# A change to a kernel

A Trainium2 kernel in raw Bass. Each change is traced through the code before it is run; then its result is given, and at the end why.

## The inputs

From the reference program:

~~~python
D_MODEL = 2048
BATCH = 1
SEQ = 256
DEPTH = 2
CHUNK = 64
Q_BLOCK = 128
N_A = DEPTH // 2
N_B = DEPTH - N_A
PLE_DIM = 256
RMS_EPS = 1e-6
NEG_INF = -1e30
SB_HEAD_DIM = 128
SB_HEADS = D_MODEL // SB_HEAD_DIM
SB_WIDTH = SB_HEADS * SB_HEAD_DIM
QK_NOPE_DIM = 128
QK_ROPE_DIM = 64
V_HEAD_DIM = 128
MLA_HEADS = D_MODEL // V_HEAD_DIM
Q_LORA_RANK = D_MODEL // 4
KV_LORA_RANK = D_MODEL // 4
MLA_WIDTH = MLA_HEADS * V_HEAD_DIM
QK_HEAD_DIM = QK_NOPE_DIM + QK_ROPE_DIM
ROPE_THETA = 10000.0
DEPTH_2 = 1
N_META = 16
MIX_WIDTH = D_MODEL
GLA_WIDTH = MIX_WIDTH // 2
POOL_WIDTH = MIX_WIDTH - GLA_WIDTH
GLA_HEADS = 4
GLA_DV = GLA_WIDTH // GLA_HEADS
GLA_DK = GLA_DV // 2
GLA_KW = GLA_HEADS * GLA_DK
GATE_RANK = 16
GATE_TAU = 16.0
POOL_WINDOWS = (2, 4, 8, 16)
POOL_GROUPS = len(POOL_WINDOWS)
POOL_GC = POOL_WIDTH // POOL_GROUPS
D_FF = 4 * D_MODEL
EPS = 1e-6
D_IN = 2 * GLA_KW + 2 * GLA_WIDTH + GATE_RANK + POOL_WIDTH
_drawn_inputs = setup_inputs
def setup_inputs(seed=0):
    out = dict(first_inputs(seed))
    for name, value in second_inputs(seed + 1).items():
        if name != "x":
            out[name + "_2"] = value
    return out
def setup_inputs(seed=0):
    import zlib
    import numpy as np
    out = dict(_drawn_inputs(seed))
    spreads = {}
    factors = {'norm1_w_2': 5.315,
     'gate_b_2': 6.104,
     'gla_norm_w_2': 8.0,
     'norm2_w_2': 14.298,
     'final_norm_w_2': 7.708,
     'pool_scale_2': 3.217}
    for name, (base, spread) in spreads.items():
        noise = np.random.default_rng([zlib.crc32(name.encode()), seed]).standard_normal(out[name].shape)
        drawn = base * np.exp(spread * noise) if base else spread * noise
        out[name] = __import__('jax').numpy.asarray(drawn.astype(out[name].dtype))
    for name, factor in factors.items():
        out[name] = (out[name] * factor).astype(out[name].dtype)
    return out
~~~

## The kernel

This version passes the check below. Parts that the changes do not touch are left out, as marked.

~~~python
from contextlib import ExitStack
import numpy as np
import concourse.bass as bass
from concourse import mybir
F32 = mybir.dt.float32
F32R = mybir.dt.float32r
ALU = mybir.AluOpType
ACT = mybir.ActivationFunctionType
AX = mybir.AxisListType.X
P = 128
SEQ = 256
TT = SEQ // P
D = 2048
KT = D // P
CH = 512
NCH = D // CH
QT = CH // P
# ... lines 18 to 21 left out
ROPE = 64
LORA = 512
LK = LORA // P
QHEAD = HD + ROPE
CHUNK = 64
META = 16
GLA_H = 4
DK = 128
DV = 256
GKW = GLA_H * DK
GRANK = 16
# ... lines 33 to 38 left out
FLIPPED = [("x1", 3), ("x3", 3), ("x5", 3)]
MOVED = [(name, c) for name, cs in (("ogA", [2]), ("x1", [3]), ("x2", [0, 1, 2]), ("x3", [3]), ("x4", [0, 1, 2]), ("x5", [0, 1, 2, 3])) for c in cs]
# ... lines 41 to 45 left out
LEN = SEQ + META
# ... lines 47 to 76 left out
def join(*hooks):
    return {u: [f for h in hooks for f in h.get(u, [])] for u in sorted({u for h in hooks for u in h})}
# ... lines 79 to 82 left out
def constants():
# ... lines 84 to 86 left out
    two = lambda a: np.concatenate([np.repeat(a[i * P:(i + 1) * P, None, :], 2, 1).reshape(P, ROPE) for i in range(TT)], 1)
    same = s // CHUNK == t // CHUNK
# ... lines 89 to 101 left out
    where, at = {}, 0
# ... lines 103 to 106 left out
def build(nc, w, const, out):
    S, units = plan()
    table, where = constants()
    ctx = ExitStack()
    with ctx:
        place = [(nc.sbuf_base + 63) // 64 * 64]
        def region(nbytes):
            at = place[0]
# ... lines 115 to 117 left out
        def sb(name, shape, dt, at):
            return nc.alloc_sbuf_tensor_at(name, shape, dt, offset=at)
        KB = 1024
# ... lines 121 to 129 left out
        p_at = region(8 * KB)
        r4 = region(9 * KB + 512)
        both = sb("both", [P, 2, KT, SEQ], F32R, r0)
# ... lines 133 to 136 left out
        bhi = sb("bhi", [P, KT, SEQ], F32R, r1)
        blo = sb("blo", [P, KT, SEQ], F32R, r1 + 16 * KB)
# ... lines 139 to 156 left out
        mov_at = region(4 * KB)
# ... lines 158 to 191 left out
        kT = sb("kT", [P, GLA_H, LEN], F32, r0 + 24 * KB)
        kvM = sb("kvM", [P, DK + DV], F32, r0 + 29 * KB)
        vT = sb("vT", [P, 2 * GLA_H, LEN], F32, nat_at)
# ... lines 195 to 198 left out
        gwT = sb("gwT", [P, KT, 2 * GRANK], F32R, r4)
        graw = sb("graw", [P, KT, GRANK], F32, r4 + 3 * KB)
# ... lines 201 to 204 left out
        logg = sb("logg", [P, TT, GKW], F32, r2 + 8 * KB)
        loggM = sb("loggM", [P, GKW], F32, r2 + 12 * KB)
        msc = sb("msc", [P, GKW], F32, r2 + 14 * KB)
        yhi, ylo = ahi[:, 8:, :], alo[:, 8:, :]
        put = [sb(f"put{g}", [P, 2, LEN], F32, p_at + g * 2 * LEN * 4 if g < 3 else r4 + 4608) for g in range(4)]
        run = [sb(f"run{i}", [P, 2, LEN], F32, r4 + i * 2 * LEN * 4) for i in range(2)]
# ... lines 211 to 213 left out
        glrT = sb("glrT", [P, LEN], F32, r4 + 4608)
        diag = sb("diag", [P, TT, P], F32, r4 + 5696)
# ... lines 216 to 221 stand in the diff
        ssqM = sb("ssqM", [P, 4], F32, st_at + 768)
        ssumM = sb("ssumM", [P, 1], F32, st_at + 800)
# ... lines 224 to 228 left out
        def const_of(name, rows=P):
            a, n = where[name]
            return tab[0:rows, a:a + n]
# ... lines 232 to 236 left out
        def sem(name):
            if name not in sems:
                sems[name] = ctx.enter_context(nc.semaphore(name))
            return sems[name]
# ... lines 241 to 245 left out
        x_done = sem("x_done")
# ... lines 247 to 301 left out
        YAT = (0, 1, 0, 1)
# ... lines 303 to 310 left out
        def _(sp):
            def load(s, j, uu, r=0):
                u = s.u0 + j * s.units + uu if isinstance(j, int) else s.u0 + uu
                if u >= RING or not isinstance(r, int):
                    sp.wait_ge(lo_done, u - RING + 1 + r)
                dst = raw[:, u % RING, 0:s.kt * s.cols].rearrange("p (k n) -> p k n", k=s.kt)
                sp.dma_start(dst, unit_source(s, j, uu)).then_inc(raw_full[u % RING], 16)
# ... lines 318 to 322 left out
            sp.dma_start(tab[:, 0:P], const[:, 0:P]).then_inc(sem("ident_in"), 16)
            def norm_rows(name, i, key, n, done):
                src = w[name] if i is None else w[name][i]
                sp.dma_start(gains[GC[key]:GC[key] + n, 0:P], src.rearrange("(a b) -> a b", b=P)).then_inc(sem(done), 16)
            norm_rows("norm_pre", 0, "pre0", 16, "pre0_rows_in")
            rows = [("norm_pre", 1, "pre1", 16), ("kv_norm", None, "kv", 16),
# ... lines 329 to 331 left out
            for uu in range(s.units):
                if uu == 0:
                    c = slice(0, 2 * P)
                    sp.dma_start(x[:, :, c], x_rows(w["x"][0])[:, :, c]).then_inc(sem("x_first_in"), 16)
                if uu == NCH + 2:
                    for l in range(2):
                        sp.dma_start(psrc[:, l], x_rows(w["p"][l, 0])).then_inc(sem(f"p_in{l}"), 16)
                load(s, 0, uu)
                if uu < NCH:
                    c = slice(uu * CH if uu else 2 * P, (uu + 1) * CH)
                    sp.dma_start(x[:, :, c], x_rows(w["x"][0])[:, :, c]).then_inc(sem(f"x_in{uu}"), 16)
            for name, i, key, n in rows:
                norm_rows(name, i, key, n, "gain_rows_in")
            sp.dma_start(tab[:, P:], const[:, P:]).then_inc(sem("tab_in"), 16)
# ... lines 346 to 352 left out
            sp.wait_ge(sem("attA_o"), HEADS // 2)
            sp.dma_start(gains[:, :], w["norm_post"][0:1, :].to_broadcast((P, D))).then_inc(sem("post_in0"), 16)
# ... lines 355 to 358 left out
            for c in range(SLOTS):
                for query, uu in slot_units(c):
                    sp.wait_ge(lo_done, u - RING + 1)
# ... lines 362 to 366 left out
                    sp.dma_start(raw[:, u % RING, 0:2 * cols].rearrange("p (k n) -> p k n", k=2),
# ... lines 368 to 370 left out
            sp.wait_ge(sem("attB_o"), HEADS // 2)
            sp.dma_start(gains[:, :], w["norm_post"][1:2, :].to_broadcast((P, D))).then_inc(sem("post_in1"), 16)
# ... lines 373 to 375 left out
            sp.wait_ge(evac_dve, S["out_b"].c0 + 4)
            sp.dma_start(metax[0:META, :], w["meta_tokens_2"]).then_inc(sem("meta_in"), 16)
            latents = w["w_in_2"][0, :, V0 + 2 * GLA_H * DV:V0 + 2 * GLA_H * DV + GRANK].rearrange("(k p) n -> p k n", p=P)
            for j in (1, 2):
                stage("gate1", j, j + 1)
                half = slice((j - 1) * (KT // 2), j * (KT // 2))
                sp.dma_start(graw[:, half, :], latents[:, half, :]).then_inc(sem("latents_in"), 16)
# ... lines 383 to 391 stand in the diff
            sp.dma_start(gains[:, :], w["final_norm_w_2"].rearrange("(a b) -> a b", a=1).to_broadcast((P, D))).then_inc(sem("final_in"), 16)
            stage("out2")
            for b in range(DFF // D):
                stage(f"up{b}")
                stage(f"down{b}")
            for t in range(TT):
                for name, done, j in (("final_dve", 1, 2), ("final_act", 1, 0), ("final_dve", 2, 3), ("final_act", 2, 1)):
                    sp.wait_ge(sem(name), 2 * t + done)
                    c = slice(j * CH, (j + 1) * CH)
                    sp.dma_start(out[0, t * P:(t + 1) * P, c], nat[:, t, c]).then_inc(sem("stored"), 16)
            sp.wait_ge(sem("stored"), 16 * TT * NCH)
        @block.tensor
        def _(pe):
# ... lines 405 to 419 left out
            def operands(name, uu):
                if name == "mixed" and uu >= 4:
                    pe.wait_ge(sem("pool_split"), uu - 3)
                elif (name, uu // 2) in MOVED:
                    pe.wait_ge(sem("split_lo"), MOVED.index((name, uu // 2)) + 1)
# ... lines 425 to 453 left out
            def ready(name, f):
# ... lines 455 to 457 left out
                elif name in X_DONE:
                    pe.wait_ge(x_done, X_DONE[name] + j + 1)
# ... lines 460 to 599 left out
            for j in range(4):
                hooks = attention_of(3 + j)
                if j == 3:
                    hooks = join(hooks, {6: [lambda: pe.wait_ge(sem("attA_o"), HEADS // 2)]}, turns("ogA", OG_EARLY))
# ... lines 604 to 657 left out
            def query_unit(u, uu, banks):
                pe.wait_ge(lo_done, u + 1)
                slot, last = u % RING, uu == S["uq"].units - 1
                for k in range(2):
                    kt, end = 2 * uu + k, last and k == 1
                    for w_, moving, n in ((whi, cqT[:, kt, :, :].rearrange("p i t -> p (i t)"), 2 * SEQ), (wlo, cqhi[:, kt, :], SEQ)):
                        for i, o in enumerate(banks):
                            at = k * 2 * QHEAD + i * P
# ... lines 666 to 743 left out
            def latents():
# ... lines 745 to 747 left out
                for kt in range(KT):
                    pe.matmul(xb[0][0:2 * GRANK, 0:LEN], gwT[:, kt, :], lhi[:, kt, :], start=kt == 0, stop=False)
                    mm = pe.matmul(xb[0][0:2 * GRANK, 0:LEN], gwT[:, kt, :], llo[:, kt, :], start=False, stop=kt == KT - 1)
# ... lines 751 to 763 stand in the diff
                    for t in range(TT):
                        at = (h % 2) * SEQ + t * P
                        mm = pe.matmul(tp[h // 2][:, at:at + P], logg[:, t, h * DK:(h + 1) * DK], const_of("gla_causal"), start=True, stop=True)
                    if h % 2:
                        mm.then_inc(sem("G"), 1)
            def sums_to_end():
                for h in range(GLA_H):
                    if h % 2 == 0:
                        pe.wait_ge(sem("eG"), 3 * (h // 2 + 1))
                    for t in range(TT):
                        at = (h % 2) * SEQ + t * P
                        mm = pe.matmul(tp[h // 2][:, at:at + P], logg[:, t, h * DK:(h + 1) * DK], const_of("gla_after"), start=True, stop=True)
# ... lines 776 to 796 left out
            def columns(name, j, hooks={}):
                s = S[name]
                c = s.c0 + j
                pe.wait_ge(evac_act, c - 1)
                pe.wait_ge(evac_dve, c - 1)
                if name == "pu" and j == 1:
                    pe.wait_ge(sem("metas_out"), 1)
                for uu in range(s.units):
                    for hook in hooks.get(uu, []):
                        hook()
                    u = s.u0 + j * s.units + uu
                    slot, first, last = u % RING, uu == 0, uu == s.units - 1
                    pe.wait_ge(lo_done, u + 1)
                    for k in range(s.kt):
                        kt = uu * s.kt + k
                        for i in range(2):
                            o, wc = acc[c % 2][i][:, 0:LEN], slice(k * PGC + i * P, k * PGC + (i + 1) * P)
                            pe.matmul(o, whi[:, slot, wc], lhi[:, kt, :], start=first and k == 0, stop=False)
                            pe.matmul(o, whi[:, slot, wc], llo[:, kt, :], start=False, stop=False)
                            mm = pe.matmul(o, wlo[:, slot, wc], lhi[:, kt, :], start=False, stop=last and k == s.kt - 1)
# ... lines 817 to 823 stand in the diff
            columns("v2", 2, {2: [lambda h=h: turn_values(h) for h in range(2)]})
            columns("v2", 3, {2: [lambda: turn_values(2)]})
            def head_in(h):
                dk, dv = slice(h * DK, (h + 1) * DK), slice(h * DV, (h + 1) * DV)
# ... lines 828 to 838 left out
                if h == 0:
                    evacuated(S["v2"].c0 + 3)
                    for i, o in enumerate(meta_out):
                        rows = slice(i * 2 * META, i * 2 * META + META)
                        mm = pe.matmul(o, kvM[rows, 0:DK], kvM[rows, DK:], start=True, stop=True)
# ... lines 844 to 890 left out
            def up(q, j):
# ... lines 892 to 897 left out
                elif j == 1:
                    pe.wait_ge(tp_done, b[0])
                    pe.wait_ge(sem("norm_ssum"), NORMS.index("norm2") + 1)
# ... lines 901 to 959 left out
        def _(act):
            ptr = [0]
            def split_to(target, r=0):
                for u in range(ptr[0], target):
# ... lines 964 to 973 left out
                    elif g is None:
                        act.activation(whi[:, u % RING, 0:n], raw[:, u % RING, 0:n], ACT.Copy).then_inc(hi_done, 1)
# ... lines 976 to 1010 left out
            def bands_moved(name, c, q, par):
                if q == 0:
                    act.wait_ge(sem("flipped"), FLIPPED.index((name, c)) + 1)
                    if MOVED.index((name, c)):
                        act.wait_ge(sem("split_lo"), MOVED.index((name, c)))
                blocks = stg[:, par].rearrange("p t (f j b) -> p t f j b", f=QT, j=P // BLK)
                for i in range(P // BLK):
                    m = act.activation(mov[q * BLK:(q + 1) * BLK, :, i], blocks[i * BLK:(i + 1) * BLK, :, :, q, :], ACT.Copy)
                m.then_inc(sem("moved"), 1)
            def hi_moved(name, c, dst, gain=None):
                act.wait_ge(sem("moved"), P // BLK * (MOVED.index((name, c)) + 1))
                src = mov[:, :].rearrange("p t i f b -> p f (t i) b")
                to = dst[:, QT * c:QT * (c + 1), :].rearrange("p f (i b) -> p f i b", b=BLK)
                if gain is None:
                    m = act.activation(to, src, ACT.Copy)
                else:
                    for k in range(QT):
                        g = gain + QT * c + k
                        m = act.activation(to[:, k], src[:, k], ACT.Copy, scale=gcol[:, g:g + 1])
                m.then_inc(sem("split_hi"), 1)
# ... lines 1031 to 1039 left out
            def sqrt_of(norm, n=TT, width=D):
                act.wait_ge(sem("norm_ssum"), NORMS.index(norm) + 1)
# ... lines 1042 to 1048 left out
            for f in range(3):
                hi_batch("x0", f, mhi, GC["pre0"])
                if f == 0:
                    act.wait_ge(raw_full[0], raw_count(0))
                    for k, done in enumerate((sem("first_hi"), hi_done)):
                        c = slice(k * CH, (k + 1) * CH)
                        act.activation(whi[:, 0, c], raw[:, 0, c], ACT.Copy).then_inc(done, 1)
# ... lines 1056 to 1059 left out
            for uu in range(1, s.units):
                if uu < 6:
                    hi_batch("x0", uu + 2, mhi, GC["pre0"])
                else:
                    n = BATCH["p", uu - 6][0]
                    act.wait_ge(tp_full, n + 1)
                    act.activation(phi[:, uu - 6], tp[n % 2][:, :].rearrange("p (i t) -> p i t", i=2), ACT.Copy).then_inc(tp_hi, 1)
# ... lines 1067 to 1072 left out
            def qk_chunk(q, i=None):
                r = 0 if i is None else i * (2 * s.units)
                along(s, q, r=r)
                for ct in range(QT):
# ... lines 1077 to 1081 left out
                    at = QT * q + ct if i is None else QT * q + ct + i * 8
# ... lines 1083 to 1085 left out
                act.activation(warm[:, 0:1], eps_col, ACT.Copy).then_inc(evac_act, 1)
# ... lines 1087 to 1102 left out
            def softplus_hi(c):
# ... lines 1104 to 1106 left out
                act.activation(tAhi[:, :, :], tA[:, :, :], ACT.Copy).then_inc(sem("attA_hi"), 1)
# ... lines 1108 to 1129 left out
            for i, name in enumerate(("suffix", "ones")):
                act.activation(sums_of[:, i, :], const_of(name), ACT.Copy).then_inc(sem("suffix_rounded"), 1)
# ... lines 1132 to 1140 left out
            for j in range(4):
                along(s, j, join(attention_of(3 + j), his("ogA", bhi, None, OG_EARLY) if j == 3 else {}))
# ... lines 1143 to 1146 left out
            def meta_in():
# ... lines 1148 to 1155 left out
                act.activation(lhi[:, :, 0:META], scaledM[:, :, :], ACT.Copy).then_inc(tp_hi, 1)
                act.wait_ge(sem("latents_in"), 32)
                act.activation(gwT[:, :, 0:GRANK], graw[:, :, :], ACT.Copy).then_inc(sem("latents_hi"), 1)
            def meta_root():
                act.wait_ge(sem("metan_ssum"), 1)
                act.activation(rootM[0:META, :], ssumM[0:META, :], ACT.Sqrt, scale=1.0 / D, bias=eps[0:META, 0:1]).then_inc(sem("metan_root"), 1)
            def og_hi(y):
                hooks = {}
# ... lines 1164 to 1170 stand in the diff
                for j in range(4):
                    p = (s.c0 + j) % 2
                    along(s, j, join(his(y, bhi, None, OG_LATE[y]), og_hi(y)) if j == 0 else {})
# ... lines 1174 to 1186 left out
                for j in range(4):
                    p = (s.c0 + j) % 2
                    split_to(s.u0 + j + 4)
                    if j % 2:
                        for f in (j - 1, j):
                            hi_batch(x1, f, ahi if layer else bhi)
# ... lines 1193 to 1197 left out
                for j in range(4):
                    c, p = s.c0 + j, (s.c0 + j) % 2
                    def last_squares(j=j):
                        act.wait_ge(x_done, 8 * layer + 4 + j)
# ... lines 1202 to 1209 left out
            def x_norm(layer, norms, junk=None):
                act.wait_ge(x_done, 8 * layer + 8)
# ... lines 1212 to 1248 left out
            def values_out(name, j, at, hooks={}):
# ... lines 1250 to 1252 left out
                act.activation(vB[:, 0, at * CH:(at + 1) * CH], acc[(s.c0 + j) % 2][0][:, :], ACT.Copy).then_inc(evac_act, 1)
# ... lines 1254 to 1260 left out
            def queries_swapped(j):
                act.wait_ge(evac_dve, q_chunk_at(j) + 1)
                half = ROPE // 2
                for i in range(4):
                    to, at = i * half, (i ^ 1) * half
                    m = act.activation(qswap[to:to + half, :], qrope[at:at + half, :], ACT.Copy)
                m.then_inc(sem("q_swapped"), 1)
            def queries_hi(j):
# ... lines 1269 to 1271 left out
                for i in range(2):
                    rows = slice(i * ROPE, (i + 1) * ROPE)
# ... lines 1274 to 1283 left out
            for c in range(SLOTS):
                for query, uu in slot_units(c):
                    if uu % 4 == 3:
                        if c:
                            act.wait_ge(sem("attB_out"), c)
                        for i in range(2):
                            act.wait_ge(sem("attB_t"), 2 * c + i + 1)
                            act.activation(pB[:, i, :], acc[0][i][:, 0:3 * P], ACT.Copy).then_inc(sem("attB_pt"), 1)
# ... lines 1292 to 1315 left out
                act.wait_ge(sem("norm1_rs"), 1)
            s = S["q2"]
            along(s, 0, join(his("x4", x4hi, GC["norm1"], LAST), {5: [queries_norm]}))
# ... lines 1319 to 1324 stand in the diff
                    act.wait_ge(sem("graw"), t + 1)
                    act.activation(soft[t], (tp[0], tp[1], xb[1])[t][0:(P if t < TT else META), :], ACT.Abs).then_inc(sem("lg"), 1)
            def gate_exp():
# ... lines 1328 to 1330 left out
            def gate_log():
# ... lines 1332 to 1334 left out
            def exps_from_start():
                for f in range(2):
                    heads, sums = slice(2 * f, 2 * f + 2), tp[f][:, :].rearrange("p (i t) -> p i t", i=2)
# ... lines 1338 to 1349 left out
                               ACT.Exp, scale=1.0 / TAU).then_inc(sem("eG"), 1)
            def columns(name, j, dst, hooks={}):
                s = S[name]
# ... lines 1353 to 1360 stand in the diff
                act.wait_ge(sem("gla_out"), h + 1)
                act.activation(nat[:, :, h * DV:(h + 1) * DV], tp[1][:, :].rearrange("p (t d) -> p t d", t=TT), ACT.Copy).then_inc(sem("gla_o"), 1)
                if h == 0:
# ... lines 1364 to 1374 left out
            for j, hooks in enumerate(({}, {1: [lambda: head_out(0)], 3: [lambda: head_out(1)]},
                                       {1: [lambda: head_out(2)], 3: [lambda: head_out(3)]}, {1: [heads_root]})):
                columns("pu", j, put[j][:, 0, :], hooks)
            def hi_pooled(g):
                act.wait_ge(sem("pooled_y"), g + 1)
                act.activation(yhi[:, 2 * g:2 * g + 2, :], run[YAT[g]][:, :, META:], ACT.Copy).then_inc(sem("pooled_hi"), 1)
# ... lines 1381 to 1404 left out
            def hi_pool(j, g):
# ... lines 1406 to 1410 left out
                act.activation(ahi[:, kt:kt + 2, :], zP[j][:, 2 * g:2 * g + 2, :], ACT.Copy).then_inc(sem("pool_hi"), 1)
            def added(s, j):
# ... lines 1413 to 1415 left out
                act.activation(stg[:, p, 0, :], acc[p][0][:, :], ACT.Copy).then_inc(evac_act, 1)
# ... lines 1417 to 1427 left out
            def up_hi(n, i):
                act.wait_ge(sem("up_h"), 2 * n + i + 1)
                kt = 4 * (n % 4) + 2 * i
                act.activation(ahi[:, kt:kt + 2, :], zT[:, n % 2, 2 * i:2 * i + 2, :], ACT.Copy).then_inc(sem("mlp_hi"), 1)
            def up_his(n):
                return {1: [lambda: up_hi(n, 0), lambda: up_hi(n, 1)]}
            for q in range(DFF // D):
                s = S[f"up{q}"]
                for j in range(4):
# ... lines 1437 to 1441 left out
                    if not q and not j:
                        act.wait_ge(sem("squares"), sq[0])
                        act.activation(warm[:, 0:1], eps_col, ACT.Copy).then_inc(sem("norm2_squares"), 1)
# ... lines 1445 to 1448 left out
                    for ct, bk in enumerate(up_banks(q, j)):
# ... lines 1450 to 1453 left out
                        act.activation(zT[:, n % 2, ct, :], bk[:, SEQ:2 * SEQ], ACT.Copy).then_inc(sem("up_half"), 1)
# ... lines 1455 to 1474 left out
        def _(dve):
            ptr = [0]
            def split_to(target, r=0):
                for u in range(ptr[0], target):
# ... lines 1479 to 1486 left out
                    elif g is None:
                        dve.tensor_tensor(wlo[:, u % RING, 0:n], raw[:, u % RING, 0:n], whi[:, u % RING, 0:n].bitcast(F32),
                                          ALU.subtract).then_inc(lo_done, 1)
# ... lines 1490 to 1511 left out
            def lo_batch(name, f, hi, lo, gain=None):
                n, k = BATCH[name, f]
                dve.wait_ge(tp_hi, k + 1)
                tiles = slice(2 * f, 2 * f + 2)
                if gain is None:
                    m = dve.tensor_tensor(lo[:, tiles, :], bank(n), hi[:, tiles, :].bitcast(F32), ALU.subtract)
                else:
                    for i in range(2):
                        g = gain(f, i) if callable(gain) else gain + 2 * f + i
                        m = dve.scalar_tensor_tensor(out=lo[:, 2 * f + i, :], in0=bank(n)[:, i, :], scalar=gcol[:, g:g + 1],
                                                     in1=hi[:, 2 * f + i, :].bitcast(F32), op0=ALU.mult, op1=ALU.subtract)
                m.then_inc(tp_done, 1)
            def flipped(src, c, par):
                for t in range(TT):
                    m = dve.transpose(stg[:, par, t, :], src[:, t, c * CH:(c + 1) * CH])
# ... lines 1527 to 1532 stand in the diff
                    m = dve.transpose(mov[q * BLK:(q + 1) * BLK, :, i],
                                      src[i * BLK:(i + 1) * BLK, :, c * CH:(c + 1) * CH].rearrange("p t (f j b) -> p t f j b", f=QT, j=P // BLK)[:, :, :, q, :])
                m.then_inc(sem("moved"), 1)
            def moves(name, c):
                return {1 + q: [lambda q=q: blocks_turned(name, c, q)] for q in range(P // BLK)}
            def lo_moved(name, c, hi, lo, gain=None):
                dve.wait_ge(sem("split_hi"), MOVED.index((name, c)) + 1)
                src = mov[:, :].rearrange("p t i f b -> p f (t i) b")
                from_hi, to = (a[:, QT * c:QT * (c + 1), :].rearrange("p f (i b) -> p f i b", b=BLK) for a in (hi, lo))
                if gain is None:
                    m = dve.tensor_tensor(to, src, from_hi.bitcast(F32), ALU.subtract)
                else:
                    for k in range(QT):
                        g = gain + QT * c + k
                        m = dve.scalar_tensor_tensor(out=to[:, k], in0=src[:, k], scalar=gcol[:, g:g + 1], in1=from_hi[:, k].bitcast(F32),
                                                     op0=ALU.mult, op1=ALU.subtract)
                m.then_inc(sem("split_lo"), 1)
# ... lines 1550 to 1558 left out
            def inverse_root(norm):
                dve.wait_ge(sem("norm_root"), NORMS.index(norm) + 1)
# ... lines 1561 to 1574 left out
            for f in range(3):
                lo_batch("x0", f, mhi, mlo, GC["pre0"])
                if f == 0:
                    for k, (ready, done) in enumerate(((sem("first_hi"), sem("first_lo")), (hi_done, lo_done))):
                        c = slice(k * CH, (k + 1) * CH)
                        dve.wait_ge(ready, 1)
                        dve.tensor_tensor(wlo[:, 0, c], raw[:, 0, c], whi[:, 0, c].bitcast(F32), ALU.subtract).then_inc(done, 1)
# ... lines 1582 to 1584 left out
            for uu in range(1, s.units):
                if uu < 6:
                    lo_batch("x0", uu + 2, mhi, mlo, GC["pre0"])
                else:
                    n, k = BATCH["p", uu - 6]
                    dve.wait_ge(tp_hi, k + 1)
                    dve.tensor_tensor(plo[:, uu - 6], bank(n), phi[:, uu - 6].bitcast(F32), ALU.subtract).then_inc(tp_done, 1)
# ... lines 1592 to 1600 left out
            def qk_scaled(q, i=None):
                dve.wait_ge(evac_dve, q + 1 if i is None else q + 1 + i * 2)
                at = QT * q if i is None else QT * q + i * 8
# ... lines 1604 to 1610 left out
            def qk_chunk(q, i=None):
                r = 0 if i is None else i * (2 * s.units)
                along(s, q, {6: [rs_row_out]} if q == 1 else {3: [lambda: qk_scaled(q - 1, i)]} if q else {}, r)
                for ct in range(QT):
                    n = QT * q + ct + 1
                    dve.wait_ge(sem("qk_lo_out"), n if i is None else n + i * 8)
                    at = QT * q + ct if i is None else QT * q + ct + i * 8
# ... lines 1618 to 1639 left out
            def softplus_lo(c):
                dve.wait_ge(sem("attA_hi"), c + 1)
                dve.tensor_tensor(tAlo[:, :, :], tA[:, :, :], tAhi[:, :, :].bitcast(F32), ALU.subtract).then_inc(sem("attA_lo"), 1)
# ... lines 1643 to 1679 left out
            for j in range(4):
                along(s, j, ahead=softplus_of(3 + j), hooks=join(attention_of(3 + j), join(los("ogA", bhi, blo, None, OG_EARLY),
                                                                             {2 * q + 1: [lambda q=q: blocks_turned("ogA", 2, q)] for q in range(P // BLK)}) if j == 3 else {}))
                gated(s.c0 + j, (s.c0 + j) % 2, j, sem("attA_o"), 2 * (j + 1))
            rsM = rs[0:META, 7, 0:1]
            def meta_in():
# ... lines 1686 to 1690 left out
                dve.tensor_tensor(llo[:, :, 0:META], scaledM[:, :, :], lhi[:, :, 0:META].bitcast(F32), ALU.subtract).then_inc(tp_done, 1)
                dve.wait_ge(sem("latents_hi"), 1)
                dve.tensor_tensor(gwT[:, :, GRANK:], graw[:, :, :], gwT[:, :, 0:GRANK].bitcast(F32), ALU.subtract).then_inc(sem("latents_lo"), 1)
# ... lines 1694 to 1698 left out
                dve.reciprocal(rsM, rootM[0:META, :]).then_inc(sem("metan_rs"), 1)
            def og_lo(y):
                hooks = {}
# ... lines 1702 to 1708 stand in the diff
                for j in range(4):
                    p = (s.c0 + j) % 2
                    along(s, j, join(los(y, bhi, blo, None, OG_LATE[y]), og_lo(y)) if j == 0 else {})
# ... lines 1712 to 1714 left out
                    cols = slice(j * CH, (j + 1) * CH)
# ... lines 1716 to 1724 left out
                for j in range(4):
                    cols = slice(j * CH, (j + 1) * CH)
                    for t, done in enumerate((evac_dve, x_done)):
# ... lines 1728 to 1733 left out
                dve.wait_ge(x_done, 8 * layer + 4)
                flipped(x, 3, 1)
                s = S[f"gate{layer}"]
                for j in range(4):
# ... lines 1738 to 1748 left out
                    dve.tensor_tensor(x[:, :, cols], x[:, :, cols], pp[:, :, cols], ALU.add).then_inc(x_done, 1)
# ... lines 1750 to 1790 left out
            def k_rope_out():
# ... lines 1792 to 1795 left out
                for i in range(2):
                    rows = slice(i * ROPE, (i + 1) * ROPE)
# ... lines 1798 to 1817 left out
            def values_out(name, j, at, hooks={}):
# ... lines 1819 to 1821 left out
                dve.tensor_copy(vB[:, 1, at * CH:(at + 1) * CH], acc[(s.c0 + j) % 2][1][:, :]).then_inc(evac_dve, 1)
# ... lines 1823 to 1834 left out
            def queries_lo(j):
                dve.wait_ge(sem("q_hi"), j + 1)
                for i in range(2):
                    rows, to = slice(i * ROPE, (i + 1) * ROPE), slice((1 - i) * ROPE, (2 - i) * ROPE)
# ... lines 1839 to 1869 left out
            for c in range(SLOTS):
                more = c + 1 < SLOTS
                scores_out(c)
                for k, (query, uu) in enumerate(slot_units(c)):
# ... lines 1874 to 1882 left out
                    if not more and k == 2:
                        for f in range(2):
                            lo_batch("ogB", f, bhi, blo)
# ... lines 1886 to 1896 left out
            def rs_out():
                n = BATCH["rsb", 0][0]
                dve.wait_ge(tp_full, n + 1)
                dve.tensor_copy(rsB[:, :], tp[n % 2][:, 0:LEN]).then_inc(tp_done, 1)
            s = S["q2"]
            along(s, 0, join(los("x4", x4hi, x4lo, GC["norm1"], LAST), {5: [queries_norm], 7: [rs_out]}))
            ended(s, 0)
# ... lines 1904 to 1913 stand in the diff
                    soft = stg[:, 1, t, :] if t < TT else msc[0:META, :]
                    dst = logg[:, t, :] if t < TT else loggM[0:META, :]
                    dve.wait_ge(sem("lg"), 2 * (TT + 1) + t + 1)
                    dve.scalar_tensor_tensor(out=dst, in0=src, scalar=0.0, in1=soft, op0=ALU.min, op1=ALU.subtract).then_inc(sem("logg"), 1)
            def columns(name, j, first, second, done, hooks={}):
                s = S[name]
                c = s.c0 + j
                along(s, j, hooks)
                ended(s, j)
                dve.tensor_tensor(second, acc[c % 2][1][:, 0:LEN], rsB[:, :], ALU.mult).then_inc(evac_dve, 1)
                if done is not None:
                    dve.wait_ge(evac_act, c + 1)
                    dve.tensor_tensor(first, first, rsB[:, :], ALU.mult).then_inc(done, 1)
            def keys_from_start():
                dve.wait_ge(sem("kT"), 2)
                dve.wait_ge(evac_dve, S["k2"].c0 + 2)
                dve.wait_ge(sem("eG"), 6)
                dve.tensor_tensor(kTc[:, :, :], kTc[:, :, :], kT[:, :, META:], ALU.mult).then_inc(sem("kinv"), 1)
            def keys_to_end():
                dve.wait_ge(sem("eG"), 9)
                dve.tensor_tensor(kendT[:, :, :], kendT[:, :, :], kT[:, :, META:], ALU.mult).then_inc(sem("kend"), 1)
                dve.wait_ge(sem("meta_zero"), 1)
                dve.tensor_tensor(mT[:, 0, :, 0:META], kT[:, :, 0:META], eM[:, :, :], ALU.mult).then_inc(sem("kend"), 1)
            def decayed_queries_out(f):
                dve.wait_ge(sem("q_zero"), 1)
                n = BATCH["qdec", f][0]
                dve.wait_ge(tp_full, n + 1)
                heads = slice(2 * f, 2 * f + 2)
                src = tp[n % 2][:, :].rearrange("p (i t q) -> p i t q", i=2, t=TT)
                decayed = eG[:, heads, :].rearrange("p i (t q) -> p i t q", t=TT)
                for half in range(2):
                    q = slice(half * CHUNK, (half + 1) * CHUNK)
# ... lines 1946 to 1948 left out
            def turned_out(name, f, dst):
                n = BATCH[name, f][0]
                dve.wait_ge(tp_full, n + 1)
                dve.tensor_copy(dst, tp[n % 2][:, 0:dst.shape[-1] * (TT if len(dst.shape) > 2 else 1)].rearrange("p (t d) -> p t d", t=TT)
# ... lines 1953 to 1960 stand in the diff
                                       {2: [lambda h=h: values_turned(h) for h in range(2)]}, {2: [lambda: values_turned(2)]})):
                columns("v2", j, vT[:, 2 * j, :], vT[:, 2 * j + 1, :], sem("vT"), hooks)
            dve.wait_ge(sem("vT"), GLA_H)
# ... lines 1964 to 2005 left out
            def pooled(g):
# ... lines 2007 to 2009 left out
                at, lo, i = u, 0, 1 - (YAT[g] + g) % 2
                for n in range(g + 1):
# ... lines 2012 to 2015 left out
                    at = run[i]
                dve.scalar_tensor_tensor(out=at[:, :, META:], in0=at[:, :, META:], scalar=1.0 / WINDOWS[g], in1=u[:, :, META:],
                                         op0=ALU.mult, op1=ALU.subtract).then_inc(sem("pooled_y"), 1)
            def lo_pooled(g):
                dve.wait_ge(sem("pooled_hi"), g + 1)
                dve.tensor_tensor(ylo[:, 2 * g:2 * g + 2, :], run[YAT[g]][:, :, META:], yhi[:, 2 * g:2 * g + 2, :].bitcast(F32),
                                  ALU.subtract).then_inc(sem("pooled_lo"), 1)
# ... lines 2023 to 2048 left out
            def lo_pool(j, g):
                dve.wait_ge(sem("pool_hi"), 2 * j + g + 1)
                kt = 8 + 4 * j + 2 * g
                dve.tensor_tensor(alo[:, kt:kt + 2, :], zP[j][:, 2 * g:2 * g + 2, :], ahi[:, kt:kt + 2, :].bitcast(F32),
                                  ALU.subtract).then_inc(sem("pool_split"), 1)
# ... lines 2054 to 2066 left out
            def up_lo(n, i):
                dve.wait_ge(sem("mlp_hi"), 2 * n + i + 1)
                kt = 4 * (n % 4) + 2 * i
                dve.tensor_tensor(alo[:, kt:kt + 2, :], zT[:, n % 2, 2 * i:2 * i + 2, :], ahi[:, kt:kt + 2, :].bitcast(F32),
                                  ALU.subtract).then_inc(sem("mlp_lo"), 1)
# ... lines 2072 to 2131 left out
                                         op0=ALU.mult, op1=ALU.mult).then_inc(sem("final_dve"), 1)
        @block.gpsimd
        def _(pool):
# ... lines 2135 to 2143 stand in the diff
                pool.wait_ge(sem("gla_clip"), h + 1)
                pool.tensor_tensor(sc[:, :, :], sc[:, :, :], const_of("gla_causal")[:, None, :].to_broadcast((P, TT, P)), ALU.mult).then_inc(sem("gla_sc"), 1)
_INS = ["x", "p", "norm_pre", "norm_post", "w_in_a", "w_out_a", "w_in_b", "q_latent_norm", "w_uq", "w_out_b", "kv_norm",
        "w_dkv", "kv_latent_norm", "w_uk", "w_uv", "w_ple_proj", "w_ple_gate", "meta_tokens_2", "norm1_w_2", "w_in_2",
        "gate_w2_2", "gate_b_2", "gla_norm_w_2", "pool_w_2", "pool_scale_2", "w_out_2", "norm2_w_2", "mlp_w1_2",
# ... lines 2149 to 2167 left out
~~~

## The check

Each version is built for the chip and then run in the instruction-level simulator with its race detector on. The run must end, and the outputs must be finite and agree with the reference within bounds. A version can fail by a data race, a semaphore race, a deadlock, NaN or inf, wrong values, a read of memory that it has not written, or a refusal by the build. The simulator fills memory that was never written with NaN and refuses most reads of bytes that still belong to an earlier tile. The race detector takes semaphore waits and drains, with what follows from them, as order. Queue order serves between TensorE's matmuls and transposes, except in the row-tile case below; on another engine it does not order a compute instruction's write after an earlier compute instruction's read, whatever the distance. It also counts as data races, when nothing orders them, two engines on one PSUM bank and 32-partition quadrant, reads included; two matmuls from different row tiles of one tiling mode into one bank and quadrant; and two Pool instructions in which different Q7 cores both read or both write the same 16 partitions, the cores being counted from each operand's start partition. A wait on an engine's compute instruction covers its earlier compute instructions. Most reads of SBUF or PSUM bytes last written under another tensor's name are refused, padding included.

## Change 1, to the kernel above

~~~diff
--- before.py
+++ after.py
@@ -216,6 +216,9 @@
         diagM = sb("diagM", [P, META], F32, r4 + 6720)
         rsB = sb("rsB", [P, LEN], F32, r4 + 6784)
         gw2 = sb("gw2", [P, GKW], F32, mov_at)
+        gw2lo = sb("gw2lo", [P, GKW], F32R, mov_at)
+        gw2hi = sb("gw2hi", [P, GKW], F32R, mov_at + 2 * KB)
+        glrS = sb("glrS", [P, LEN], F32R, p_at + 6 * LEN * 4)
         decay = sb("decay", [P, GLA_H, 4], F32, r2 + 7 * KB)
         sc = sb("sc", [P, TT, P], F32, r4 + 8 * KB)
         scaledM = sb("scaledM", [P, KT, META], F32, r4 + 8 * KB)
@@ -383,9 +386,9 @@
             stage("gate1", 3)
             stage("q2")
             sp.wait_ge(x_done, 16)
-            for i in range(2):
+            for i in range(4):
                 sp.dma_start(gw2[i * GRANK:(i + 1) * GRANK, :], w["gate_w2_2"][0]).then_inc(sem("gate_in"), 16)
-            sp.dma_start(gw2[2 * GRANK:2 * GRANK + 1, :], w["gate_b_2"]).then_inc(sem("gate_in"), 16)
+            sp.dma_start(gw2[4 * GRANK:4 * GRANK + 1, :], w["gate_b_2"]).then_inc(sem("gate_in"), 16)
             for name in ("k2", "v2", "pu", "r2", "pool"):
                 stage(name)
             sp.wait_ge(sem("gla_rs"), 1)
@@ -751,13 +754,15 @@
                 mm.then_inc(sem("latents"), 1)
             def gate_logits():
                 pe.wait_ge(tp_done, b[0])
-                pe.wait_ge(sem("gate_in"), 48)
-                pe.wait_ge(sem("latents_out"), 1)
-                rows = slice(0, 2 * GRANK + 1)
+                pe.wait_ge(sem("gate_split"), 2)
+                pe.wait_ge(sem("latents_split"), 2)
+                pe.wait_ge(sem("latents_one"), 1)
+                rows = slice(0, 4 * GRANK + 1)
                 for t in range(TT + 1):
                     n, at = (P, META + t * P) if t < TT else (META, 0)
                     o = (tp[0], tp[1], xb[1])[t]
-                    pe.matmul(o[0:n, :], glrT[rows, at:at + n], gw2[rows, :], start=True, stop=True).then_inc(sem("graw"), 1)
+                    pe.matmul(o[0:n, :], glrS[rows, at:at + n], gw2hi[rows, :], start=True, stop=False)
+                    pe.matmul(o[0:n, :], glrS[rows, at:at + n], gw2lo[rows, :], start=False, stop=True).then_inc(sem("graw"), 1)
             def sums_from_start():
                 pe.wait_ge(sem("logg"), 3)
                 for h in range(GLA_H):
@@ -817,7 +822,7 @@
                     mm.then_inc(unit_used, 1)
             product(S["q2"], 0, x4hi, x4lo, need="x4", hooks=join(turns("x4", LAST), {7: [turn_rs]}))
             latents()
-            columns("k2", 0, {1: [gate_logits]})
+            columns("k2", 0, {2: [gate_logits]})
             columns("k2", 1, {3: [sums_from_start]})
             columns("v2", 0, {2: [sums_to_end]})
             columns("v2", 1, {1: [lambda f=f: turn_decayed_queries(f) for f in range(2)], 3: [lambda t=t: turn_keys(t) for t in range(TT)]})
@@ -1164,7 +1169,7 @@
                 if (y, 2) in MOVED:
                     hooks = join(hooks, {1: [lambda: hi_moved(y, 2, bhi)]})
                 if (y, 3) in FLIPPED:
-                    hooks = join(hooks, {1 + 2 * q: [lambda q=q: bands_moved(y, 3, q, 1)] for q in range(2)}, {4: [lambda: hi_moved(y, 3, bhi)]})
+                    hooks = join(hooks, {(2 + q if (y, 2) in MOVED else 1 + 2 * q): [lambda q=q: bands_moved(y, 3, q, 1)] for q in range(2)}, {4: [lambda: hi_moved(y, 3, bhi)]})
                 return hooks
             def post(layer, y, x1, x2, gain, norms):
                 s = S[f"out_{'ab'[layer]}"]
@@ -1319,6 +1324,13 @@
             ended(s, 0)
             act.wait_ge(evac_dve, s.c0)
             scaled(stg[:, 0, 0, :], acc[s.c0 % 2][0][:, :], "norm1", 0).then_inc(evac_act, 1)
+            def gate_hi():
+                act.wait_ge(sem("gate_in"), 80)
+                rows = slice(0, 4 * GRANK + 1)
+                act.activation(gw2hi[rows, :], gw2[rows, :], ACT.Copy).then_inc(sem("gate_split"), 1)
+            def latents_hi():
+                act.wait_ge(sem("latents_out"), 1)
+                act.activation(glrS[0:2 * GRANK, :], glrT[0:2 * GRANK, :], ACT.Copy).then_inc(sem("latents_split"), 1)
             soft = [stg[:, 1, t, :] for t in range(TT)] + [msc[0:META, :]]
             def gate_abs():
                 for t in range(TT + 1):
@@ -1353,8 +1365,8 @@
                 along(s, j, hooks)
                 ended(s, j)
                 act.activation(dst, acc[(s.c0 + j) % 2][0][:, 0:LEN], ACT.Copy).then_inc(evac_act, 1)
-            columns("k2", 0, kT[:, 0, :], {1: [gate_abs], 2: [gate_exp], 3: [gate_log]})
-            columns("k2", 1, kT[:, 2, :], {3: [exps_from_start]})
+            columns("k2", 0, kT[:, 0, :], {0: [gate_hi], 1: [latents_hi], 2: [gate_abs], 3: [gate_exp]})
+            columns("k2", 1, kT[:, 2, :], {0: [gate_log], 3: [exps_from_start]})
             for j, hooks in enumerate(({2: [exps_to_end]}, {}, {}, {})):
                 columns("v2", j, vT[:, 2 * j, :], hooks)
             def head_out(h):
@@ -1527,6 +1539,8 @@
                 m.then_inc(sem("flipped"), 1)
             def blocks_turned(name, c, q):
                 src = nat if name.startswith("og") else x
+                if (name, c) in FLIPPED and MOVED.index((name, c)):
+                    dve.wait_ge(sem("split_lo"), MOVED.index((name, c)))
                 if q == 0:
                     dve.wait_ge(x_done if name in ("x2", "x4") else evac_dve, {"ogA": S["g"].c0 + 1, "x2": 5, "x4": 13, "x5": S["out2"].c0 + 1}[name] + c)
                 for i in range(P // BLK):
@@ -1702,7 +1716,7 @@
                 if (y, 2) in MOVED:
                     hooks = join(hooks, {1: [lambda: lo_moved(y, 2, bhi, blo)]})
                 if (y, 3) in FLIPPED:
-                    hooks = join(hooks, {2 * q - 3: [lambda q=q: blocks_turned(y, 3, q)] for q in (2, 3)}, {4: [lambda: lo_moved(y, 3, bhi, blo)]})
+                    hooks = join(hooks, {(q if (y, 2) in MOVED else 2 * q - 3): [lambda q=q: blocks_turned(y, 3, q)] for q in (2, 3)}, {4: [lambda: lo_moved(y, 3, bhi, blo)]})
                 return hooks
             def post(layer, y, x1, x2, gain, norms):
                 s = S[f"out_{'ab'[layer]}"]
@@ -1904,10 +1918,16 @@
             scaled(stg[:, 0, 1, :], acc[s.c0 % 2][1][:, :], "norm1", 1).then_inc(evac_dve, 1)
             def latents_out():
                 dve.wait_ge(sem("latents"), 1)
-                dve.wait_ge(sem("latents_one"), 1)
                 dve.wait_ge(tp_done, BATCH["rsb", 0][0] + 1)
                 rows = slice(0, 2 * GRANK)
                 dve.tensor_tensor(glrT[rows, :], xb[0][rows, 0:LEN], rsB[rows, :], ALU.mult).then_inc(sem("latents_out"), 1)
+            def latents_split():
+                dve.wait_ge(sem("gate_split"), 1)
+                rows = slice(0, 4 * GRANK + 1)
+                dve.tensor_tensor(gw2lo[rows, :], gw2[rows, :], gw2hi[rows, :].bitcast(F32), ALU.subtract).then_inc(sem("gate_split"), 1)
+                dve.wait_ge(sem("latents_split"), 1)
+                rows = slice(0, 2 * GRANK)
+                dve.tensor_tensor(glrS[2 * GRANK:4 * GRANK, :], glrT[rows, :], glrS[rows, :].bitcast(F32), ALU.subtract).then_inc(sem("latents_split"), 1)
             def log_gates():
                 for t in range(TT + 1):
                     src = (tp[0], tp[1], xb[1][0:META, :])[t][:, :]
@@ -1953,8 +1973,8 @@
                                 if len(dst.shape) > 2 else tp[n % 2][:, 0:dst.shape[-1]]).then_inc(tp_done, 1)
             def values_turned(h):
                 turned_out("vT", h, vC[:, :, h * DV:(h + 1) * DV])
-            columns("k2", 0, kT[:, 0, :], kT[:, 1, :], sem("kT"), {0: [latents_out]})
-            columns("k2", 1, kT[:, 2, :], kT[:, 3, :], sem("kT"), {0: [log_gates]})
+            columns("k2", 0, kT[:, 0, :], kT[:, 1, :], sem("kT"), {0: [latents_out], 1: [latents_split]})
+            columns("k2", 1, kT[:, 2, :], kT[:, 3, :], sem("kT"), {1: [log_gates]})
             for j, hooks in enumerate(({1: [keys_from_start], 3: [keys_to_end]},
                                        {1: [lambda f=f: decayed_queries_out(f) for f in range(2)],
                                         3: [lambda t=t: turned_out("kend", t, kend[:, t, :]) for t in range(TT)]},
@@ -2135,9 +2155,9 @@
             pool.wait_ge(sem("attA_o"), HEADS // 2)
             pool.memset(krlo[:, :, :].bitcast(F32), 0.0).then_inc(sem("kr_zero"), 1)
             pool.wait_ge(sem("attB_o"), SLOTS)
-            pool.memset(glrT[2 * GRANK:2 * GRANK + 1, :], 1.0).then_inc(sem("latents_one"), 1)
+            pool.wait_ge(x_done, 16)
+            pool.memset(glrS[4 * GRANK:4 * GRANK + 1, :].bitcast(F32), 1.0).then_inc(sem("latents_one"), 1)
             pool.wait_ge(sem("latents_one"), 1)
-            pool.wait_ge(x_done, 16)
             pool.memset(q4[:, :, :, :, :], 0.0).then_inc(sem("q_zero"), 1)
             pool.memset(mT[:, :, :, :], 0.0).then_inc(sem("meta_zero"), 1)
             for h in range(GLA_H):
~~~

### Trace

1. Hunks in order.
 - Buffers: `gw2lo` (F32R) on `mov_at`, the bytes of `gw2`; `gw2hi` at `mov_at + 2 * KB`; `glrS` at `p_at + 6 * LEN * 4`.
 - SP: four weight copies instead of two, bias row 32 becomes 64, `gate_in` reaches 80.
 - PE `gate_logits`: K goes from 33 to 65, two F32R matmuls per bank, waits on `gate_split`, `latents_split`, `latents_one`; its hook moves from 1 to 2.
 - ACT: the `og_hi` hook index; new `gate_hi`, `latents_hi`; gate hooks shift.
 - DVE: a `split_lo` wait in `blocks_turned`; the `og_lo` index; `latents_out` loses its `latents_one` wait; new `latents_split`; `log_gates` moves to hook 1.
 - Pool: the ones row moves to `glrS`, after `x_done` 16.

2. Space. `gw2` takes 512*4 = 2048 bytes, so `gw2hi` covers 2048..4095 of the 4096-byte `region(4 * KB)`. LEN = 272, so `glrS` starts at 6528 and ends at 7616, inside `p_at`'s 8192. `put0` to `put2` end at 3*2176 = 6528, so they abut it. Other tenants of `p_at` are in lines left out. No region grows.

3. Does the gate DMA overwrite `mov` while x4 is being split? SP still issues it after `stage("q2")` and `x_done` 16. The earlier DMA wrote rows 0..32 of the first 2 KB; `lo_moved` reads all 128 partitions and both t halves in each instruction. The new rows 33..64 therefore meet the same reading instructions, already ordered against the old rows. `gw2hi` is written only after `act.wait_ge(sem("gate_in"), 80)`, which follows that DMA; 5 DMAs * 16 = 80, and only the full count is awaited, as the Trainium skill requires for DMA completion.

4. Can `gw2lo` be written over `gw2`? The subtract reads `gw2` and writes the same addresses element for element, with no shift. The Trainium skill's warning about overlapping operands concerns a partial overlap in two-port modes, and an fp32 `tensor_tensor` has none of those. ACT's read of `gw2` finishes before it through `dve.wait_ge(sem("gate_split"), 1)`. Nothing reads the bytes as `gw2` afterwards, and PE reads them as `gw2lo`, the name that wrote them.

5. Coverage of `glrS`. Rows 0..31 are written by ACT, 32..63 by DVE, 64 by Pool, each over all 272 columns. PE reads rows 0..64, columns 16..143, 144..271, then 0..15. `gw2hi` and `gw2lo` are written on rows 0..64, filled by four 16-row copies and the bias row. No unwritten byte is read.

6. Arithmetic. `glrT` rows 0..15 and 16..31 are the products with `gwT`'s rounded and residual halves, so two copies of the weight sum them. Rows 32..63 are the rounding residuals of those rows, again against two copies. Row 64 is one times the bias. The first matmul uses the rounded weight, the second its residual, so together they give (hi + lo)(whi + wlo) + bias. The first has start=True and each output has its own bank, so the second accumulates correctly. `graw` rises only on the second. K = 65 is within 128 and N = 512 fits a bank.

7. Operand legality. The residual subtract has both SBUF inputs at partition 0 and its output at 32, so the inputs share a quadrant. A shifted output has a printed precedent in `queries_lo`'s `rows, to`. Pool's memset starts at partition 64, through the F32 view as `krlo` does; 1.0 survives rounding.

8. Is DVE's read of `glrT` after its own write ordered? DVE writes and raises `latents_out`; ACT waits for that, copies, raises `latents_split` to 1; DVE waits for 1 before subtracting, then raises it to 2. `gate_split` has the same ACT-then-DVE order. PE waits for 2 on both, and for `latents_one` 1, so each threshold has one meaning.

9. Did removing DVE's `latents_one` wait uncover anything? The row it guarded is no longer in `glrT`; Pool no longer touches that buffer. DVE writes only after PE's `latents`, which lies past `out_b`, gate1 and q2. On `glrS`, Pool now waits for `x_done` 16, and ACT's write reaches the same point through `latents_out`. Later, `put[3]` covers `glrT`'s bytes in pu; ACT gets there only past `graw`, which PE raises after DVE's subtract.

10. Could the hooks deadlock? ACT k2/0 hook 0 needs SP alone. DVE hook 0 needs PE's `latents`, issued before k2. ACT hook 1 needs DVE hook 0; DVE hook 1 needs ACT hooks 0 and 1. PE at unit 2 needs DVE hook 1 and the splits of units 0 and 1. ACT hook 2 (`gate_abs`) needs PE hook 2, the same offset as the former 1 and 1. In k2/1, ACT logs at hook 0, DVE reads `lg` 7 to 9 at hook 1, PE waits for `logg` 3 at unit 3, ACT exponentiates at hook 3. There is no cycle; the body of `along` is left out, but the relative distances do not tighten.

11. PSUM. The gates hold tp[0], tp[1] and xb[1] until `log_gates`. The next printed writer of tp, `sums_from_start`, waits for `logg` 3. DVE's reads begin at `lg` 7, after all three ACT absolute values, so ACT and DVE do not meet in a bank.

12. The `og` hooks. `FLIPPED` holds only x1, x3 and x5 with chunk 3, and y is a name beginning with `og` by the helper's use, so `(y, 3) in FLIPPED` is false and both index changes are inert.

13. Can the new `split_lo` wait block DVE on itself? For x1, x3 and x5 at chunk 3 the indices are 1, 5 and 12, so it asks for `lo_moved` of ogA 2, x2 2 and x5 2. DVE itself raises those. Were one later in its order, the turn would already destroy `mov` before the split read it, giving wrong values before the change. ACT's `bands_moved` waits for the same count.

14. Weighing. No certain or possible fault followed from the printed lines. The riskiest new access is `glrS` in the tail of `p_at`; its ordering rests on `pool.wait_ge(x_done, 16)` and the `latents_out` chain, with the hidden tenants of `p_at` as residual risk. The expected result is a pass.

Verdict before the run: it passes the check (chance of passing: 80 in 100).

### Result

The version passed the check. It also gave the right result on a Trainium2 chip.

## Why change 1 passed

A near version failed with a data race:

~~~text
RaceCondition: Serialization hazard (Pool instruction with Q7 core 0 writing SBUF partitions 64-79 then Pool instruction with Q7 core 4 writing SBUF partitions 64-79): the earlier instruction is Pool instruction #6 and engine Pool is only synchronized with Pool instructions through #5 when the current instruction issues; two Q7 cores both reading, or both writing, the same 16 SBUF partitions at the same time can corrupt data and hang the Pool engine (seen on trn2 hardware). Make the Pool engine wait for the earlier instruction's completion before it issues the current one.
Earlier instruction:
[cut]
~~~

From that version to this one:

~~~diff
--- before.py
+++ after.py
@@ -2158,4 +2158,5 @@
             pool.wait_ge(x_done, 16)
             pool.memset(glrS[4 * GRANK:4 * GRANK + 1, :].bitcast(F32), 1.0).then_inc(sem("latents_one"), 1)
+            pool.wait_ge(sem("latents_one"), 1)
             pool.memset(q4[:, :, :, :, :], 0.0).then_inc(sem("q_zero"), 1)
             pool.memset(mT[:, :, :, :], 0.0).then_inc(sem("meta_zero"), 1)
~~~

The riskiest point is on Pool's own queue. The new ones row is a memset on `glrS[4 * GRANK:4 * GRANK + 1, :]`: 4 * 16 = 64, so the operand starts at partition 64. Counted from the operand's start, Q7 core 0 does that write. The next Pool memset, `q4[:, :, :, :, :]`, spans the tile; if it starts at partition 0, as the message's core 4 fits, core 4 serves partitions 64 to 79. Two cores then write the same 16 partitions; the hazard is counted by partition, so the buffers need not share a byte.

The change keeps `pool.wait_ge(sem("latents_one"), 1)` between the two. The memset itself raises that semaphore, so the wait covers its completion before `q4` issues. Moving `x_done` 16 above the memset adds no order after it.

The near version lacks only this wait. Its message names core 0 writing 64-79, then core 4 writing 64-79, with Pool synchronized only through #5 and the earlier instruction #6. The cut text names neither instruction, but the added wait is for the `glrS` memset's own semaphore, and that memset is the only printed Pool operand sliced to start at partition 64, so it is the earlier one; the later one is a memset behind the wait, `q4` being the first. The rule comes from the message, which cites trn2 hardware. The Trainium skill's GPSIMD page adds that consecutive Pool instructions are no barrier between the cores. The near version's chip run: not run.

The trace in hindsight. The forecast was right, but no step tested the deciding hazard: step 7 checks that the memset "starts at partition 64" only for legality, and step 14 credits `pool.wait_ge(x_done, 16)`, not the `latents_one` wait after the memset.

Step 10 is false where it says "the relative distances do not tighten": `log_gates` moves from hook 0 to hook 1 while PE's `sums_from_start` stays at unit 3, so that gap falls from 3 to 2.

Step 3's order for the gate DMA and steps 2 and 10 rest partly on left-out lines: other `p_at` tenants, `stage` and `along`. The simulator pass settles those doubts for the checker; the right result on the chip is one further run.

To carry over. When a Pool instruction's operand moves to another start partition, recount its Q7 cores from that start, compare them with the neighbouring Pool instructions' partitions even if the buffers differ, and look for a Pool wait on the earlier instruction's completion.
